# A change to a kernel

A Trainium2 kernel in raw Bass. Each change is traced through the code before it is run; then its result is given, and at the end why.

## The inputs

From the reference program:

~~~python
D_MODEL = 1024
BATCH = 1
SEQ = 256
DEPTH = 1
HEAD_DIM = 64
N_HEADS_MOBA = 8
N_HEADS_FOX = 8
MOBA_WIDTH = N_HEADS_MOBA * HEAD_DIM
FOX_WIDTH = N_HEADS_FOX * HEAD_DIM
MIX_WIDTH = MOBA_WIDTH + FOX_WIDTH
IN_WIDTH = 3 * MOBA_WIDTH + 3 * FOX_WIDTH + N_HEADS_FOX
MOBA_BLOCK = 256
MOBA_TOPK = 3
MOBA_QCHUNK = 64
FOX_QBLOCK = 128
N_BUCKETS = 32
MAX_DISTANCE = 128
N_MEM = 256
XATTN_HEADS = 4
XATTN_HEAD_DIM = D_MODEL // XATTN_HEADS
PEER_HEADS = 8
PEER_NKEYS = 128
PEER_N_EXPERTS = PEER_NKEYS * PEER_NKEYS
PEER_TOPK = 16
PEER_DKEY = 128
PEER_TOKEN_CHUNK = 128
EPS = 1e-6
NEG_INF = -1e30
kernel_name = "hymba_moba_fox_peer_layer"
_drawn_inputs = setup_inputs
def setup_inputs(seed: int = 0) -> dict:
    key = jax.random.key(seed)
    ks = jax.random.split(key, 24)
    nrm = lambda k, shape, s: jax.random.normal(k, shape, jnp.float32) * s
    gain = lambda k, shape: 1.0 + 0.01 * jax.random.normal(k, shape, jnp.float32)
    L = DEPTH
    return {
        "x": nrm(ks[0], (BATCH, SEQ, D_MODEL), 1.0),
        "mem": nrm(ks[1], (BATCH, N_MEM, D_MODEL), 1.0),
        "norm_mix": gain(ks[2], (L, D_MODEL)),
        "w_in": nrm(ks[3], (L, D_MODEL, IN_WIDTH), D_MODEL ** -0.5),
        "b_forget": 2.0 + 0.1 * jax.random.normal(ks[4], (L, N_HEADS_FOX), jnp.float32),
        "rel_bias": nrm(ks[5], (N_BUCKETS, N_HEADS_MOBA), 0.5),
        "g_moba_out": gain(ks[6], (L, MOBA_WIDTH)),
        "g_fox_out": gain(ks[7], (L, FOX_WIDTH)),
        "w_out": nrm(ks[8], (L, MIX_WIDTH, D_MODEL), MIX_WIDTH ** -0.5),
        "norm_xattn": gain(ks[9], (L, D_MODEL)),
        "norm_mem": gain(ks[10], (L, D_MODEL)),
        "w_xq": nrm(ks[11], (L, D_MODEL, D_MODEL), D_MODEL ** -0.5),
        "w_xk": nrm(ks[12], (L, D_MODEL, D_MODEL), D_MODEL ** -0.5),
        "w_xv": nrm(ks[13], (L, D_MODEL, D_MODEL), D_MODEL ** -0.5),
        "w_xo": nrm(ks[14], (L, D_MODEL, D_MODEL), D_MODEL ** -0.5),
        "norm_ffn": gain(ks[15], (L, D_MODEL)),
        "w_peer_query": nrm(ks[16], (L, D_MODEL, PEER_HEADS * PEER_DKEY), D_MODEL ** -0.5),
        "peer_subkeys_1": nrm(ks[17], (L, PEER_HEADS, PEER_NKEYS, PEER_DKEY // 2), (PEER_DKEY // 2) ** -0.5),
        "peer_subkeys_2": nrm(ks[18], (L, PEER_HEADS, PEER_NKEYS, PEER_DKEY // 2), (PEER_DKEY // 2) ** -0.5),
        "peer_expert_down": nrm(ks[19], (L, PEER_N_EXPERTS, D_MODEL), D_MODEL ** -0.5),
        "peer_expert_up": nrm(ks[20], (L, PEER_N_EXPERTS, D_MODEL), PEER_HEADS ** -0.5),
        "norm_final": gain(ks[21], (D_MODEL,)),
    }
def setup_inputs(seed=0):
    import zlib
    import numpy as np
    out = dict(_drawn_inputs(seed))
    spreads = {}
    factors = {'norm_mix': 3.129,
     'g_moba_out': 5.164,
     'g_fox_out': 5.415,
     'norm_xattn': 8.0,
     'norm_mem': 8.0,
     'norm_ffn': 35.944,
     'norm_final': 30.019}
    for name, (base, spread) in spreads.items():
        noise = np.random.default_rng([zlib.crc32(name.encode()), seed]).standard_normal(out[name].shape)
        drawn = base * np.exp(spread * noise) if base else spread * noise
        out[name] = __import__('jax').numpy.asarray(drawn.astype(out[name].dtype))
    for name, factor in factors.items():
        out[name] = (out[name] * factor).astype(out[name].dtype)
    return out
~~~

## The kernel

This version passes the check below. Parts that the changes do not touch are left out, as marked.

~~~python
import math
from contextlib import ExitStack
import numpy as np
import concourse.bass as bass
from concourse import mybir
P = 128
D = 1024
SEQ = 256
T = SEQ // P
M = 256
KC = D // P
HD = 64
NH = 8
BLK = 512
XH_N, XHD = 4, 256
PH, PK = 8, 16
NKEY = 128
N_BUCKETS, MAX_DISTANCE = 32, 128
EPS = 1e-6
NEG = -1e30
W_SLOTS = 6
MEM_SLOT = 5
HC = BLK // 2
NS = 12
DMA_SCRATCH = 4096
NB = 2
SIDE_END = 149
RINGS = ((0, 7), (49, 8), (81, 10), (101, 12), (SIDE_END, 8))
RING = RINGS[-1][1]
FIRST_LOOPED, LOOPED = 11, 4
LAG = 4
SPT = PH * PK
FDIST = 384
GAINS = 40
XH_W = 2 * T * D + GAINS
# ... lines 36 to 49 left out
def hybrid_layer(nc, A, out, bias_scratch):
    f32, i32, u32, f32r = mybir.dt.float32, mybir.dt.int32, mybir.dt.uint32, mybir.dt.float32r
    ALU, ACT, AX = mybir.AluOpType, mybir.ActivationFunctionType, mybir.AxisListType
# ... lines 53 to 57 left out
    SLOT = dict(zip(blocks, (0, 1, 2, 3, 4, 0, 1, 2, 3, 4, 0, 1, 2, 3, 4, MEM_SLOT)))
    NTH = {key: [k for k in blocks if SLOT[k] == SLOT[key]].index(key) + 1 for key in blocks}
    BEFORE = {key: [k for k in blocks if SLOT[k] == SLOT[key]][NTH[key] - 2] for key in blocks if NTH[key] > 1}
    halves = [(name, b, i) for name, b in blocks[:10] for i in range(2)]
    HN = {key: q for q, key in enumerate(halves)}
    def half_job(q):
        name, b, i = halves[q]
        return {"w_xk": ("mK", b, i), "w_xv": ("mV", b, i), "w_in": ("wina" if b in (2, 5) else "winv", b, i)}[name]
    def HN_of(st):
        return HN[({"mK": "w_xk", "mV": "w_xv"}[st[0]], st[1], st[2])]
    def quarters(name, t, i):
        return [(name, t, i, part) for part in range(4)]
    def high(q):
        return [("high", q, 0)] if q < len(halves) else []
    def low(q):
        return [("low", q, 0)] if q < len(halves) else []
    def pair(name, t, p):
        return [(name, t, 2 * p), (name, t, 2 * p + 1)] if p < NH else []
    def whole_pair(t, p, between=()):
        return pair("PT", t, p) + pair("S", t, p + 1) + list(between) + pair("O", t, p)
    W_HALVES = 12
    main = [("first", 0, j) for j in range(4)] + [("second", 0, j) for j in range(2)] + [half_job(0)]
# ... lines 80 to 85 left out
    beside = {3: [("bias", 0, 0), ("f_parts", 0, 0)], 4: [("forget", 0, 0)], 5: [("root_m", 0, 0), ("root_m", 0, 1)],
              6: [("turn", 1, 0), ("fexp", 0, 0)], 7: [("spread", 1, 0)], 8: [("fsum", 0, 0)],
              9: [("m_parts", 0, 0)], 10: [("m_parts", 0, 1)]}
    for q in range(3, W_HALVES):
        ahead = q + 2 if q < W_HALVES - 1 else len(halves)
        main += high(ahead) + [half_job(q)] + low(ahead) + beside.get(q, [])
    fill = sum([quarters(*half_job(q)) for q in range(W_HALVES, len(halves) - 1)], [])
    main += pair("S", 0, 0) + high(W_HALVES + 1)
    late = low(W_HALVES + 1)
    for p in range(NH):
        now = fill[:4 - p % 2]
        fill = fill[len(now):]
        main += now[:2] + pair("PT", 0, p) + pair("S", 0, p + 1)
# ... lines 99 to 102 left out
        main += late + now[2:3] + pair("O", 0, p) + now[3:]
        late = []
        for st in now[2:]:
            if st[3] == 3:
                main += high(HN_of(st) + 2)
                late += low(HN_of(st) + 2)
        main += {4: [("o_out", 0, 0), ("o_root", 0, 0), ("o_scale", 0, 0)],
                 6: [("oT", 0, 0)]}.get(p, [])
    main += late + [("o_out", 0, 1), ("o_root", 0, 1)]
    wout, xq = [quarters("wout", 0, b) for b in range(2)], [quarters("xq", 0, b) for b in range(2)]
    last = quarters(*half_job(len(halves) - 1))
    main += wout[0][:2] + pair("S", 1, 0) + wout[1][:2] + [("o_scale", 0, 1), ("oT", 0, 1)]
    main += whole_pair(1, 0, wout[0][2:3]) + wout[0][3:] + whole_pair(1, 1, wout[1][2:3]) + wout[1][3:]
    main += last[:1] + [("xT", 0, 0)] + last[1:2] + [("xT", 0, 1), ("root_x", 0, 0)]
    main += xq[0][:1] + whole_pair(1, 2, xq[0][1:2]) + [("rstd_x", 0, 0)]
    main += last[2:] + whole_pair(1, 3, xq[0][2:3]) + xq[0][3:]
    main += xq[1][:1] + [("xS", 0, 0)] + xq[1][1:2] + [("xS", 0, 1), ("xnorm", 0, 0)]
    main += xq[1][2:3] + whole_pair(1, 4, [("xPT", 0, 0), ("xnorm", 0, 1)] + xq[1][3:]) + [("xPT", 0, 1), ("xO", 0, 0)]
    main += whole_pair(1, 5, [("xS", 0, 2)]) + [("xO", 0, 1), ("xnorm", 0, 2)]
# ... lines 122 to 141 left out
    HURRIED = (("wq_next", 0, 0), ("sc_next", 0, 0), ("sc_next", 0, 1), ("wq", 0, 0), ("sc", 0, 0), ("sc", 0, 1))
    OWN = ("root_x", "rstd_x", "xnorm", "square_p", "root_p", "rstd_p")
    def after_slot(n, products):
        own = []
        for i, (at, st) in enumerate(slots):
            if products and isinstance(at, tuple):
                own += [(i, st + (part,)) for part, when in enumerate(at) if when == n]
            elif products:
                own += [(i, st + (None,))] if at == n else []
            else:
                last = at[-1] if isinstance(at, tuple) else at
                own += [(i, st)] if (last if st[0] in OWN else last + (1 if st in HURRIED else LAG)) == n else []
        own.sort(key=lambda e: (e[1][0] in ("xPT",), e[0]))
        return [st for _, st in own]
    def buffer(n):
        since, size = [r for r in RINGS if r[0] <= n][-1]
        return (n - since) % size
    def diag_of(n):
        return (n - SIDE_END) % RING if n >= SIDE_END else (n - SIDE_END) % NS
    LOOP_AT = (FIRST_LOOPED - 1) * PK - 10
    LOOP_END = LOOP_AT + LOOPED * PK
    def dot_of(n):
        return LOOP_AT + (n - LOOP_AT) % PK if LOOP_AT <= n < LOOP_END else n
    def users(n):
        return [m for m in range(n) if buffer(m) == buffer(n)]
    FREED_BY = {3: ("wout", 1, 1), 5: ("wout", 1, 0), 7: ("xq", 1, 1), 9: ("xO", 1, XH_N - 1), 11: ("xo", 1, 1)}
    def block_heads(name, t, b):
        if name.endswith("_first"):
            return range(1)
        if name.endswith("_next"):
            return range(1, 2)
        return range(2 if t == 0 and b == 0 else 4 * b, 4 * b + 4)
    TOP = ("keys", "key places", "keys out", "more keys", "more key places", "candidates", "sums", "sum places",
# ... lines 175 to 177 left out
        for j, part in enumerate(TOP):
# ... lines 179 to 185 left out
    def whole(steps, part):
        return [st[:3] for st in steps if len(st) == 3 or st[3] in (None, part)]
# ... lines 188 to 196 left out
    MN = {key: n for n, key in enumerate(m_jobs)}
    VN = {key: n for n, key in enumerate(v_jobs)}
    AN = {key: n for n, key in enumerate(a_jobs)}
    ctx = ExitStack()
    with ctx:
        def sb(name, shape, dt=f32):
            return ctx.enter_context(nc.sbuf_tensor(name, shape, dt))
        def pb(name, shape, dt=f32):
            return ctx.enter_context(nc.psum_tensor(name, shape, dt))
        def sem(name):
            return ctx.enter_context(nc.semaphore(name))
        first = ExitStack()
        with first:
            W_r, SPARE_r, QKVB_r, XH_r, SG_r, diag_r = [
                first.enter_context(nc.sbuf_tensor(name + "_r", shape, f32r))
                for name, shape in (("weights", [P, W_SLOTS, KC * BLK]), ("spare", [P, 4, D]), ("qkvb", [P, 8, D]),
                                    ("x_and_h", [P, XH_W]), ("scaled_gffn", [P, 2, D]), ("diag", [P, NS, P]))]
        W = sb("weights", [P, W_SLOTS, KC * BLK])
        SPARE = sb("spare", [P, 4, D])
        QKVB = sb("qkvb", [P, 8, D])
        XH = sb("x_and_h", [P, XH_W])
        SG = sb("scaled_gffn", [P, 2, D])
        diag = sb("diag", [P, NS, P])
        Q, K = [QKVB[:, 2 * i:2 * i + 2, :].rearrange("p a (c t x) -> p (a c) t x", t=T, x=P) for i in range(2)]
        V = QKVB[:, 4:6, :]
        B = QKVB[:, 6:8, :].rearrange("p a (h x) -> p (a h) x", h=4)
        gcol = XH[:, 2 * D:2 * D + GAINS]
        X = [XH[:, 0:D], XH[:, 3 * D + GAINS:XH_W]]
        HTpage = [XH[:, D:2 * D], XH[:, 2 * D + GAINS:3 * D + GAINS]]
        HT = [h.rearrange("p (c x) -> p c x", c=KC) for h in HTpage]
        KM = sb("mem_k", [P, KC, M])
        VM = sb("mem_v", [P, 2, D])
        XS = SG[:, 0, :]
        XQ = XS[:, :].rearrange("p (c x) -> p c x", c=KC)
        gffn = SG[:, 1, :]
        ident = sb("ident", [P, P])
        FM = sb("fox_mask", [P, SEQ])
        Ssb = sb("s_sb", [P, 2, SEQ])
        spare_row = sb("spare_row", [P, 2 * D])
        both = spare_row[:, 0:D].rearrange("p (a x) -> p a x", a=4)
        Pr, PT = both[:, 0:2, :], both[:, 2:4, :]
        XPr = sb("x_probs", [P, 2, M])
        XPT = sb("x_probs_t", [P, 2, M])
        skT = sb("subkeys_t", [P, PH, NKEY])
        wf = sb("w_forget", [P, KC, NH])
# ... lines 242 to 269 left out
        IDX = sb("expert_idx", [P, 3, PK], i32)
        GATE = sb("gates", [P, 3, PK])
# ... lines 272 to 282 left out
        ROWS = [QKVB[:, 2 * i:2 * i + 2, :].rearrange("p a x -> p (a x)") for i in range(NB)]
# ... lines 284 to 286 left out
        w_query = [of.rearrange("p a x -> p (a x)").rearrange("p (k c) -> p k c", k=KC)
                   for of in (SPARE[:, :, :], QKVB[:, 4:8, :])]
        def wslot(name, b):
            return SLOT[(name, b)]
        def wblk(name, b):
            return W[:, wslot(name, b), :].rearrange("p (k c) -> p k c", k=KC)
        SALL = [XH[:, 0:2 * D], W[:, wslot("w_xq", 1), 0:2 * D]]
        head_scores = FM[:, :]
        QR = [XS[:, :].rearrange("p (h x) -> p h x", h=PH),
              W[:, wslot("w_xq", 0), 0:D].rearrange("p (h x) -> p h x", h=PH)]
        gfin = sb("gfin", [P, D])[:, :]
        spread_of = [XPr[:, w, :] for w in range(2)]
        ones, turned = XPT[:, 0, 0:P], XPT[:, 1, :].rearrange("p (t x) -> p t x", t=T)
        brow = Pr[0:NH, :, :].rearrange("p a x -> p (a x)")[:, 0:FDIST]
        onehot = Ssb[0:N_BUCKETS + 1, :, :].rearrange("p a x -> p (a x)")[:, 0:FDIST]
        YS = X
        WH_r = [SPARE_r[:, 2 * i:2 * i + 2, :].rearrange("p a x -> p (a x)").rearrange("p (k c) -> p k c", k=KC)
# ... lines 304 to 310 left out
        M_cols, ML_r = [of[:, 1, :].rearrange("p (k x) -> p k x", k=KC) for of in (MEMS, MEMS_r)]
        def half_block(q, of):
            wname, b, half = halves[q]
            return of[:, wslot(wname, b), :].rearrange("p (h k c) -> p h k c", h=2, k=KC)[:, half, :, :]
# ... lines 315 to 320 left out
        YP = [y, v_pair]
        HP = [hp, a_pair]
        v_full, v_free = sem("v_full"), sem("v_free")
# ... lines 324 to 329 left out
        ld_sk, ld_rel, ld_wf, ld_gffn, ld_gfin = (sem("ld_sk"), sem("ld_rel"), sem("ld_wf"), sem("ld_gffn"),
                                                  sem("ld_gfin"))
# ... lines 332 to 334 left out
        w_full = [sem(f"w_full{i}") for i in range(W_SLOTS)]
# ... lines 336 to 339 left out
        xs_done = sem("xs_done")
        brow_out, ld_bias = sem("brow_out"), sem("ld_bias")
        table_touched, touch_ready = sem("table_touched"), sem("touch_ready")
        sums_zero = sem("sums_zero")
        fz, fe, fe1, fl, nc_ready = sem("fz"), sem("fe"), sem("fe1"), sem("fl"), sem("nc_ready")
        high_ready, low_ready = sem("high_ready"), sem("low_ready")
        mh_ready, ml_ready, hh_ready, hl_ready = sem("mh_ready"), sem("ml_ready"), sem("hh_ready"), sem("hl_ready")
        p_ready, o_full = sem("p_ready"), sem("o_full")
        o_raw = sem("o_raw")
        xmax, xp = sem("xmax"), sem("xp")
        top_in, top_exp, idx_ready, gate_ready = sem("top_in"), sem("top_e"), sem("idx_ready"), sem("gate_ready")
        row_in = [sem(f"row_in{i}") for i in range(max(size for _, size in RINGS))]
        scores_in, idx_staged, idx_copied, inverse_in = (sem("scores_in"), sem("idx_staged"), sem("idx_copied"),
# ... lines 353 to 361 left out
        def bank_of(key):
            if key in MN:
                return mb[MN[key] % 2]
            return vb[VN[key] % 2] if key in VN else ab[AN[key] % 2]
        def full(key):
            if key in MN:
                return m_full, MN[key] + 1
            return (v_full, VN[key] + 1) if key in VN else (a_full, AN[key] + 1)
        def freed(key):
            if key in MN:
                by_vector = key[0] in ("wout", "mK")
                return (m_added if by_vector else m_free,
                        len([k for k in m_jobs[:MN[key] + 1] if (k[0] in ("wout", "mK")) == by_vector]))
            return (v_free, VN[key] + 1) if key in VN else (a_free, AN[key] + 1)
        roots = [st for st in ordered if st[0] in ("root_m", "root_h", "o_root", "root_x", "root_p")]
        roots += [("root_y", 0, 0)]
        BY_STEPS = [st for st in roots if st[1] == 1 and st[0] in ("root_x", "root_p")] + [("root_y", 0, 0)]
        SUMS = {key: n + 1 for n, key in enumerate(roots)}
        SQ = {key: n + 1 for n, key in enumerate(st for st in roots if st not in BY_STEPS)}
        scales = [st for st in whole(main, 3) + [st for _, st in slots]
                  if st[0] in ("scale_m", "scale_h", "o_scale")]
        XN = {key: n + 1 for n, key in enumerate(scales)}
        SN = {key[1:]: n for n, key in enumerate(st for st in main if st[0] == "S")}
        def col(name, t, i):
            return {"root_m": i, "root_h": 2 + t, "o_root": 4 + 2 * t + i, "root_x": 8 + 2 * t,
                    "root_p": 9 + 2 * t, "root_y": 12}[name]
# ... lines 388 to 390 left out
        LAST = T * SPT - 1
# ... lines 392 to 394 left out
        def rms(name, t):
            return stat[:, col(name, t, 0):col(name, t, 0) + 1]
        MEM = [MEMS[:, 0, m * D:(m + 1) * D] for m in range(2)]
        block = ctx.enter_context(nc.Block())
        @block.sync
        def _(sp):
            def used_up(name, b):
                if name == "w_out":
                    return full(("wout", 1, b))
                return full(half_job(HN[(name, b, 1)]))
            def load_block(name, b):
                key = (name, b)
                if key in BEFORE:
                    sp.wait_ge(*used_up(*BEFORE[key]))
                sp.dma_start(W[:, SLOT[key], :], A[name][b]).then_inc(w_full[SLOT[key]], 16)
            slot, some = SLOT[("w_in", 0)], KC // 2 * HC
            pieces = (XH[:, 2 * D:2 * D + GAINS + 2 * SEQ], HTpage[1][:, 2 * SEQ:4 * SEQ], HTpage[0])
# ... lines 412 to 421 left out
            sp.dma_start(W[:, slot, 2 * some:4 * some], A["w_in"][blocks[1][1]][:, 2 * some:4 * some])\
                .then_inc(w_full[slot], 16)
            load_block(*blocks[2])
            sp.wait_ge(rel_one, 1)
# ... lines 426 to 440 left out
                sp.dma_start(B[:, h, :], toeplitz).then_inc(ld_bias, 16)
            for name, b in (("w_xk", 1), ("w_xv", 0), ("w_xv", 1)):
                load_block(name, b)
            sp.dma_start(skT[:, :, :], A["subkeys_cols"]).then_inc(ld_sk, 16)
            load_block("w_out", 0)
            load_block("w_out", 1)
            sp.wait_ge(*full(("wina", 5, 1)))
            sp.dma_start(gffn[:, :], A["norm_ffn"][0:1, :].broadcast_to([P, D])).then_inc(ld_gffn, 16)
            load_block("w_xq", 0)
            load_block("w_xq", 1)
            sp.wait_ge(*full(("mV", 1, 1)))
            load_block("w_xo", 0)
            load_block("w_xo", 1)
            for b in range(2):
                if b == 1:
                    sp.wait_ge(o_full, 2 * T)
                sp.dma_start(w_query[b].rearrange("p k c -> p (k c)"), A["w_peer_query"][b]).then_inc(ld_query[b], 16)
# ... lines 458 to 467 left out
        def _(pool):
            def link(ins, n):
                ins.then_inc(pool_ch, 1)
                pool.wait_ge(pool_ch, n)
# ... lines 472 to 478 left out
            pool.affine_select(out=FM[:], in_=FM[:], compare_op=ALU.is_ge, fill=NEG, base=P,
                               pattern=[[-1, SEQ]], channel_multiplier=1).then_inc(fm_ready, 1)
            pool.memset(diag_r[:, 0:6, :].bitcast(f32), 0.0).then_inc(sums_zero, 1)
            pool.iota(iota16[:], [[1, PK]], base=0, channel_multiplier=0,
                      allow_small_or_imprecise_dtypes=True).then_inc(io_ready, 1)
# ... lines 484 to 488 left out
            for n in range(T * SPT):
# ... lines 490 to 500 left out
                elif buffer(n) in FREED_BY:
                    pool.wait_ge(*full(FREED_BY[buffer(n)]))
                if n < LAST - 1:
                    pool.indirect_dma_start(ROWS[buffer(n)], None, expert_rows,
# ... lines 505 to 515 left out
        def _(act):
# ... lines 517 to 519 left out
            def square(key, src, junk):
                norm_n[0] += 1
                n = col(*key)
                nc.scalar.activation(junk, src, ACT.Square, scale=D ** -0.5 if key in BY_STEPS else 1.0,
                                     accum_out=stat[:, n:n + 1]).then_inc(sum_done, 1)
            def root(key, src, junk, width):
                square(key, src, junk)
                root_of_sum(key, width)
            def root_of_sum(key, width):
                n = col(*key)
                if key in BY_STEPS:
                    return
                act.wait_ge(sum_done, norm_n[0])
                nc.scalar.activation(stat[:, n:n + 1], stat[:, n:n + 1], ACT.Sqrt, bias=eps[:, 0:1],
                                     scale=1.0 / width).then_inc(sq_done, 1)
            def job(key):
                act.wait_ge(*full(key))
                return bank_of(key)
            def step(name, t, i):
# ... lines 539 to 547 left out
                elif name == "bias":
                    src = job(key)
                    act.copy(brow, src[0:NH, 0:FDIST]).then_inc(a_free, 1)
                    act.wait_ge(a_free, AN[key] + 1)
                    act.dma_start(bias_scratch, brow.unsqueeze(1).broadcast_to([NH, P, FDIST])).then_inc(brow_out, 16)
                elif name == "mV":
                    src = job(key)
# ... lines 555 to 559 left out
                elif name == "m_parts":
                    act.wait_ge(ld_mem_cols, 16)
                    for k in range(4 * i, 4 * i + 4):
                        act.mul(MH_r[:, k, :], M_cols[:, k, :], gcol[:, 24 + k:25 + k]).then_inc(mh_ready, 1)
                elif name == "first":
                    own = slice(2 * i, 2 * i + 2)
                    act.wait_ge(ld_cols[min(i, 2)], 16)
                    for k in range(2 * i, 2 * i + 2):
                        act.mul(HH_r[:, k, :], H_cols[k], gcol[:, k:k + 1]).then_inc(hh_ready, 1)
                    act.wait_ge(w_first[min(i, 2)], 16)
                    act.copy(WH_r[0][:, own, :], half_block(0, W)[:, own, :]).then_inc(first_high, 1)
                elif name == "second":
                    own = slice(4 * i, 4 * i + 4)
                    act.wait_ge(w_full[SLOT[blocks[0]]] if i else w_tail, 16)
                    act.copy(WH_r[1][:, own, :], half_block(1, W)[:, own, :]).then_inc(first_high, 1)
                elif name == "spread":
                    src = job(key)
                    act.copy(spread_of[t], src[:, 0:SEQ]).then_inc(m_free, 1)
                elif name == "high":
                    wname, b, half = halves[t]
                    if t == 2:
                        act.wait_ge(w_second, 16)
                    else:
                        act.wait_ge(w_full[SLOT[(wname, b)]], 16 * NTH[(wname, b)])
                    act.wait_ge(*full(half_job(t - 2)))
                    act.copy(WH_r[t % 2], half_block(t, W)).then_inc(high_ready, 1)
                elif name == "sqrt_table":
                    nc.scalar.activation(stat[:, 15:16], eps[:, 0:1], ACT.Sqrt)
                elif name == "f_parts":
                    act.wait_ge(ld_wf, 32)
                    act.copy(wfh[:, :, :], wf[:, :, :]).then_inc(hh_ready, 1)
                elif name == "fexp":
                    act.wait_ge(fz, 1)
# ... lines 593 to 603 left out
                elif name == "S":
                    n, nk = SN[(t, i)], (t + 1) * P
                    act.wait_ge(v_free, VN[key] + 1)
                    if n >= 2:
                        prev = [k for k, v in SN.items() if v == n - 2][0]
                        act.wait_ge(a_full, AN[("PT",) + prev] + 1)
                    nc.scalar.activation(Pr[:, n % 2, 0:nk], Ssb[:, n % 2, 0:nk], ACT.Exp,
                                         bias=nmx[:, n % 2:n % 2 + 1], scale=-1.0,
                                         accum_out=rsum[:, t, i:i + 1]).then_inc(p_ready, 1)
                elif name == "PT":
                    src, n, nk = job(key), SN[(t, i)], (t + 1) * P
                    act.copy(PT[:, n % 2, 0:nk], src[:, 0:nk]).then_inc(a_free, 1)
                elif name == "o_root":
                    act.wait_ge(o_raw, 2 * t + i + 1)
                    junk = QKVB[:, 1, :] if t else XS
                    root(key, HTpage[t][:, i * BLK:(i + 1) * BLK], junk[:, i * BLK:(i + 1) * BLK], BLK)
                elif name == "root_x":
                    act.wait_ge(*freed(("wout", t, 0)))
                    act.wait_ge(*freed(("wout", t, 1)))
                    root(key, X[t], HTpage[t] if t else XS[:, :], D)
                elif name == "xq":
                    src = job(key)
                    act.mul(XQ[:, 4 * i:4 * i + 4, :], src[:, :].rearrange("p (c x) -> p c x", c=4),
                            XHD ** -0.5).then_inc(freed(key)[0], 1)
                elif name == "xS":
                    n = t * XH_N + i
# ... lines 630 to 664 left out
            def top_softmax(H):
                act.wait_ge(top_in, H + 1)
                nc.scalar.activation(texp[:], tv[:], ACT.Exp, bias=tneg[:, 0:1], scale=rms("root_p", H // PH),
                                     accum_out=tsum[:, 0:1])\
                    .then_inc(top_exp, 1)
# ... lines 670 to 683 left out
            def looped_head(n):
                for H in range(FIRST_LOOPED, FIRST_LOOPED + LOOPED):
                    at = (H - 1) * PK - 10
                    if n == at - 3:
                        act.wait_ge(*freed(("sc", 1, 2 * ((H - PH) // 4) + 1)))
                        act.copy(head_scores, SALL[1][:, (H - PH) * 2 * NKEY:(H - PH + 1) * 2 * NKEY])\
                            .then_inc(scores_in, 1)
                    if n == at + PK + 1:
                        act.wait_ge(inverse_in, H - FIRST_LOOPED + 1)
                        nc.scalar.activation(GATE[:, H % 3, :], texp[:, :], ACT.Copy, scale=tinv[:, 0:1])\
                            .then_inc(gate_ready, 1)
# ... lines 695 to 721 left out
        def _(dve):
            chain = [0]
            def link(ins):
                ins.then_inc(dve_ch, 1)
                chain[0] += 1
                dve.wait_ge(dve_ch, chain[0])
            def job(key):
                dve.wait_ge(*full(key))
                return bank_of(key)
            def rstd(key):
                c = col(*key)
                if key in BY_STEPS:
                    return rsqrt_by_steps(key, stat[:, c:c + 1])
                dve.wait_ge(sq_done, SQ[key])
                link(nc.vector.reciprocal(stat[:, c:c + 1], stat[:, c:c + 1]))
                return stat[:, c:c + 1]
# ... lines 738 to 752 left out
            def gained(key, half, dst, c0):
                src = job(key)
                gain = gcol[:, c0 + 4 * half:c0 + 4 * half + 4].unsqueeze(2).broadcast_to([P, 4, P])
                nc.vector.tensor_tensor(dst[:, 4 * half:4 * half + 4, :],
                                        src[:, :].rearrange("p (c x) -> p c x", c=4),
                                        gain, ALU.mult).then_inc(freed(key)[0], 1)
            def step(name, t, i):
# ... lines 760 to 832 left out
                elif name == "projected" or name == "winv" and HN[("w_in", t, i)] > 1:
                    src, b = job(("winv", t, i)), t
                    dve.wait_ge(*freed(("spread", 0, 0)))
                    lo = (b // 3) * 4 + 2 * i
                    dst = (Q if b % 3 == 0 else K)[:, lo:lo + 2, :, :]
                    nc.vector.scalar_tensor_tensor(
                        out=dst.rearrange("p c t x -> p c (t x)"), in0=src[:, :].rearrange("p (c x) -> p c x", c=2),
                        scalar=HD ** -0.5 if b % 3 == 0 else 1.0,
                        in1=spread_of[0].unsqueeze(1).broadcast_to([P, 2, SEQ]),
                        op0=ALU.mult, op1=ALU.mult).then_inc(v_free, 1)
                elif name == "mK":
                    src = job(key)
                    dve.wait_ge(*freed(("spread", 1, 0)))
                    nc.vector.tensor_tensor(KM[:, 4 * t + 2 * i:4 * t + 2 * i + 2, :],
                                            src[:, :].rearrange("p (c x) -> p c x", c=2),
                                            spread_of[1].unsqueeze(1).broadcast_to([P, 2, M]), ALU.mult)\
                        .then_inc(freed(key)[0], 1)
                elif name == "S":
                    n, nk = SN[(t, i)], (t + 1) * P
# ... lines 852 to 858 left out
                    nc.vector.tensor_tensor_reduce(out=Ssb[:, n % 2, 0:nk], in0=src[:, 0:nk], in1=add,
                                                   scale=-1.0, scalar=3e38, op0=ALU.add, op1=ALU.min,
                                                   accum_out=nmx[:, n % 2:n % 2 + 1]).then_inc(v_free, 1)
                elif name == "o_out":
                    own = slice(i * NH, (i + 1) * NH)
# ... lines 864 to 869 left out
                        rinv[:, t, own].unsqueeze(2).broadcast_to([P, NH, HD]),
                        ALU.mult).then_inc(o_raw, 1)
                elif name == "o_scale":
                    r = rstd(("o_root", t, i))
                    part = HTpage[t][:, i * BLK:(i + 1) * BLK]
                    nc.vector.tensor_scalar(part, part, r, None, ALU.mult).then_inc(xs_done, 1)
                elif name == "oT":
                    gained(key, i, HT[t], 8)
                elif name in ("wout", "xo"):
                    src = job(key)
                    part = X[t][:, i * BLK:(i + 1) * BLK]
                    nc.vector.tensor_tensor(part, src[:, :], part, ALU.add).then_inc(freed(key)[0], 1)
                elif name == "rstd_x":
                    rstd(("root_x", t, 0))
# ... lines 884 to 898 left out
                elif name == "xO":
                    src = job(key)
                    nc.vector.tensor_copy(XQ[:, 2 * i:2 * i + 2, :],
                                          src[:, 0:2 * P].rearrange("p (c x) -> p c x", c=2)).then_inc(v_free, 1)
                elif name == "pT":
                    gained(key, i, HT[t], 32)
            def start_dots():
                dve.wait_ge(*freed(("xq", 0, 1)))
                dve.wait_ge(ld_gffn, 16)
                nc.vector.tensor_tensor(HP[0][:, :], X[0], gffn[:, :], ALU.mult).then_inc(hp_ready, 1)
            top_n = [0]
            def t_mark(ins):
                ins.then_inc(top_ch, 1)
                top_n[0] += 1
                return top_n[0]
            def after(k):
                dve.wait_ge(top_ch, k)
# ... lines 916 to 919 left out
                def experts(ks, nk, nb, skip=0):
                    own = slice(ks.start + skip, ks.stop)
                    after(t_mark(nc.vector.tensor_tensor(
                        hot[:, :, ks, 0:nb], pabf[:, :, ks].unsqueeze(3).broadcast_to([P, 2, nk, nb]),
                        iota16[:, 0:nb].unsqueeze(1).unsqueeze(1).broadcast_to([P, 2, nk, nb]), ALU.is_equal)))
                    after(t_mark(nc.vector.tensor_tensor(
                        hot[:, :, ks, 0:nb], hot[:, :, ks, 0:nb],
                        kf[:, :, 0:nb].unsqueeze(2).broadcast_to([P, 2, nk, nb]), ALU.mult)))
                    after(t_mark(nc.vector.tensor_reduce(picked[:, :, ks], hot[:, :, ks, 0:nb], AX.X, ALU.add)))
                    nc.vector.scalar_tensor_tensor(out=IDX[:, 0, own], in0=picked[:, 0, own], scalar=float(NKEY),
                                                   in1=picked[:, 1, own], op0=ALU.mult, op1=ALU.add)\
                        .then_inc(idx_ready, 1)
# ... lines 932 to 1072 left out
            def static_scores(H):
                return SALL[H // PH][:, (H % PH) * 2 * NKEY:(H % PH + 1) * 2 * NKEY]
            def dot(n, turn=None):
                rows, at = ROWS[buffer(n)][:, 0:D], 16 * (len(users(n)) + 1)
                dve.wait_ge(row_in[buffer(n)], at if turn is None else turn * (16 * PK // RING) + at)
                nc.vector.tensor_tensor_reduce(out=rows, in0=HP[n // SPT][:, :], in1=rows,
                                               scale=1.0, scalar=0.0, op0=ALU.mult, op1=ALU.add,
                                               accum_out=dots[:, dot_of(n):dot_of(n) + 1]).then_inc(dot_done, 1)
            def start_second():
                dve.wait_ge(a_free, len(a_jobs))
                nc.vector.tensor_tensor(HP[1][:, :], X[1], gffn[:, :], ALU.mult).then_inc(hp_ready, 1)
            def finish_first():
                r = rstd(("root_y", 0, 0))
                dve.wait_ge(ld_gfin, 16)
                nc.vector.scalar_tensor_tensor(out=YS[0], in0=YP[0][:, :], scalar=r, in1=gfin,
                                               op0=ALU.mult, op1=ALU.mult).then_inc(out_ready, 1)
# ... lines 1089 to 1146 left out
        def _(pe):
            def bank_for(key):
                before = MN if key in MN else VN if key in VN else AN
                jobs = m_jobs if key in MN else v_jobs if key in VN else a_jobs
                if before[key] >= 2:
                    pe.wait_ge(*freed(jobs[before[key] - 2]))
                return bank_of(key)
            def weights(name, b):
                pe.wait_ge(w_full[SLOT[(name, b)]], 16 * NTH[(name, b)])
                return wblk(name, b)
            def transposes(key, rows, half):
                bank = bank_for(key)
                for c in range(4):
                    k = 4 * half + c
                    ins = nc.tensor.transpose(bank[:, c * P:(c + 1) * P], rows[:, k * P:(k + 1) * P], ident[:, :])
                ins.then_inc(full(key)[0], 1)
            def product(bank, lo, n, lhs, rhs, chunks=KC, some=None):
                for k in some or range(chunks):
                    ins = nc.tensor.matmul(bank[:, lo:lo + n], lhs(k), rhs(k), start=(k == 0), stop=(k == chunks - 1))
                return ins
            def split_product(bank, lo, n, a_high, a_low, b_high, b_low, some=range(KC), begins=True, ends=True):
                for k in some:
                    for p, (a, b) in enumerate(((a_high, b_high), (a_high, b_low), (a_low, b_high))):
                        ins = nc.tensor.matmul(bank[:, lo:lo + n], a(k), b(k),
                                               start=(begins and k == 0 and p == 0),
                                               stop=(ends and k == KC - 1 and p == 2))
                return ins
            def h_high(k):
                return HH_r[:, k, :]
            def h_low(k):
                return HL_r[k]
            def mem_high(k):
                return MH_r[:, k, :]
            def mem_low(k):
                return ML_r[:, k, :]
# ... lines 1182 to 1198 left out
            def first_product(bank):
                w_low, w_high = half_block(0, W_r), WH_r[0]
                for j in range(4):
                    pe.wait_ge(hl_ready, 2 * j + 2)
                    pe.wait_ge(first_low, j + 1)
                    for c in range(2):
                        own = slice(c * P, (c + 1) * P)
                        ins = split_product(bank, c * SEQ, SEQ, lambda k: w_high[:, k, own],
                                            lambda k: w_low[:, k, own], h_high, h_low, range(2 * j, 2 * j + 2),
                                            c == 0, c == 1)
                return ins
            def quarter(part):
                return range(4) if part is None else range(part, part + 1)
            def step(name, t, i, part=None):
# ... lines 1213 to 1239 left out
                elif name in ("winv", "wina"):
# ... lines 1241 to 1247 left out
                    if ends:
                        ins.then_inc(full(key)[0], 1)
                elif name == "S":
                    if SN[(t, i)] == 0:
                        pe.wait_ge(a_free, AN[("wina", 5, 1)] + 1)
                        pe.wait_ge(v_free, VN[("winv", 4, 1)] + 1)
                        pe.wait_ge(nc_ready, 1)
                    nk = (t + 1) * P
# ... lines 1256 to 1278 left out
                elif name == "O":
                    n = SN[(t, i)]
                    pe.wait_ge(a_free, AN[("PT", t, i)] + 1)
                    if t and i % NH == 0:
                        pe.wait_ge(o_raw, 2 * (t - 1) + i // NH + 1)
# ... lines 1284 to 1288 left out
                elif name == "oT":
                    pe.wait_ge(xs_done, XN[("o_scale", t, i)])
                    transposes(key, HTpage[t], i)
                elif name == "wout":
                    w, bank = wblk("w_out", i), bank_of(key)
                    if begins:
                        weights("w_out", i)
                        bank_for(key)
                    for c in quarter(part):
                        if c in (0, 2):
                            pe.wait_ge(*freed(("oT", t, c // 2)))
                        ins = product(bank, 0, BLK, lambda k: HT[t][:, k, :], lambda k: w[:, k, :],
                                      some=range(2 * c, 2 * c + 2))
                    if ends:
                        ins.then_inc(full(key)[0], 1)
                elif name == "xT":
                    pe.wait_ge(*freed(("wout", t, i)))
                    transposes(key, X[t], i)
                elif name == "xq":
                    w, bank = wblk("w_xq", i), bank_of(key)
                    if begins:
                        weights("w_xq", i)
                        pe.wait_ge(v_free, VN[("xT", t, 1)] + 1)
                        bank_for(key)
                    for c in quarter(part):
                        ins = product(bank, c * P, P, lambda k: w[:, k, c * P:(c + 1) * P], lambda k: HT[t][:, k, :])
                    if ends:
                        ins.then_inc(full(key)[0], 1)
                elif name == "xS":
                    pe.wait_ge(*freed(("xq", t, i // 2)))
                    pe.wait_ge(*freed(("mK", i // 2, i % 2)))
                    bank = bank_for(key)
                    product(bank, 0, M, lambda j: XQ[:, 2 * i + j, :], lambda j: KM[:, 2 * i + j, :], 2)\
# ... lines 1322 to 1330 left out
                elif name == "xO":
                    pe.wait_ge(a_free, AN[("xPT", t, i)] + 1)
                    pe.wait_ge(*freed(("mV", i // 2, i % 2)))
                    bank = bank_for(key)
                    for c in range(2):
# ... lines 1336 to 1339 left out
                elif name == "xo":
                    w, bank = wblk("w_xo", i), vb[VN[key] % 2]
                    if begins:
                        weights("w_xo", i)
                        pe.wait_ge(v_free, VN[("xO", t, XH_N - 1)] + 1)
                        bank_for(key)
                    for c in quarter(part):
# ... lines 1347 to 1392 left out
            def y_start(t, b):
                nc.tensor.matmul(YP[t][:, b * BLK:(b + 1) * BLK], ident[:, :], X[t][:, b * BLK:(b + 1) * BLK],
                                 start=True, stop=False)
            def up(n, i, r, t, last):
                pe.wait_ge(diag_done, n + 1)
                for b in range(2):
                    ins = nc.tensor.matmul(YP[t][:, b * BLK:(b + 1) * BLK], diag[:, i, :],
                                           ROWS[r][:, D + b * BLK:D + (b + 1) * BLK], start=False, stop=last)
                ins.then_inc(up_used, 1)
            def flat_up(n):
                up(n, diag_of(n), buffer(n), n // SPT, n % SPT == SPT - 1)
            def warm(products):
                for _ in range(products):
                    nc.tensor.matmul(y[:, 0:P], ident[:, :], ident[:, :], start=True, stop=True)
# ... lines 1407 to 1432 left out
INPUTS = ["x", "mem", "norm_mix", "w_in", "b_forget", "rel_bias", "g_moba_out", "g_fox_out", "w_out", "norm_xattn",
          "norm_mem", "w_xq", "w_xk", "w_xv", "w_xo", "norm_ffn", "w_peer_query", "peer_subkeys_1",
          "peer_subkeys_2", "peer_expert_down", "peer_expert_up", "norm_final"]
def kernel(**inputs):
# ... lines 1437 to 1444 left out
    def columns(a):
        return np.ascontiguousarray(a.T.reshape(KC, P, -1).transpose(1, 0, 2))
    def weight_blocks(w, halves):
        k, c = w.shape[0] // P, BLK // halves
        parts = w.reshape(k, P, w.shape[1] // BLK, halves, c).transpose(2, 1, 3, 0, 4)
        return np.ascontiguousarray(parts.reshape(w.shape[1] // BLK, P, k * BLK))
# ... lines 1451 to 1465 left out
    for key, a in arrays.items():
        aps[key[3:]] = nc.dram_tensor(key, a.shape, mybir.dt.from_np(a.dtype), kind="ExternalInput").ap()
    out = nc.dram_tensor("out", (1, SEQ, D), mybir.dt.float32, kind="ExternalOutput").ap()
    bias_scratch = nc.dram_tensor("bias_scratch", (NH, P, FDIST), mybir.dt.float32).ap()
# ... lines 1470 to 1473 left out
~~~

## The check

Each version is built for the chip and then run in the instruction-level simulator with its race detector on. The run must end, and the outputs must be finite and agree with the reference within bounds. A version can fail by a data race, a semaphore race, a deadlock, NaN or inf, wrong values, a read of memory that it has not written, or a refusal by the build. The simulator fills memory that was never written with NaN and refuses most reads of bytes that still belong to an earlier tile.

## Change 1, to the kernel above

~~~diff
--- before.py
+++ after.py
@@ -89,6 +89,9 @@
     for q in range(3, W_HALVES):
         ahead = q + 2 if q < W_HALVES - 1 else len(halves)
         main += high(ahead) + [half_job(q)] + low(ahead) + beside.get(q, [])
+    out_parts = [(b, 2 * half + c) for half in range(2) for b in range(2) for c in range(2)]
+    def out_split(n):
+        return [("out_high", n, 0), ("out_low", n, 0)]
     fill = sum([quarters(*half_job(q)) for q in range(W_HALVES, len(halves) - 1)], [])
     main += pair("S", 0, 0) + high(W_HALVES + 1)
     late = low(W_HALVES + 1)
@@ -106,13 +109,14 @@
             if st[3] == 3:
                 main += high(HN_of(st) + 2)
                 late += low(HN_of(st) + 2)
-        main += {4: [("o_out", 0, 0), ("o_root", 0, 0), ("o_scale", 0, 0)],
-                 6: [("oT", 0, 0)]}.get(p, [])
+        main += {4: [("o_out", 0, 0), ("o_root", 0, 0), ("o_scale", 0, 0)] + out_split(0), 5: out_split(1),
+                 6: [("oT", 0, 0)] + out_split(2), 7: out_split(3)}.get(p, [])
     main += late + [("o_out", 0, 1), ("o_root", 0, 1)]
     wout, xq = [quarters("wout", 0, b) for b in range(2)], [quarters("xq", 0, b) for b in range(2)]
     last = quarters(*half_job(len(halves) - 1))
-    main += wout[0][:2] + pair("S", 1, 0) + wout[1][:2] + [("o_scale", 0, 1), ("oT", 0, 1)]
-    main += whole_pair(1, 0, wout[0][2:3]) + wout[0][3:] + whole_pair(1, 1, wout[1][2:3]) + wout[1][3:]
+    main += wout[0][:2] + pair("S", 1, 0) + [("o_scale", 0, 1)] + out_split(4) + wout[1][:2] + [("oT", 0, 1)] + out_split(5)
+    main += pair("PT", 1, 0) + pair("S", 1, 1) + out_split(6) + wout[0][2:3] + pair("O", 1, 0) + wout[0][3:] + out_split(7)
+    main += whole_pair(1, 1, wout[1][2:3]) + wout[1][3:]
     main += last[:1] + [("xT", 0, 0)] + last[1:2] + [("xT", 0, 1), ("root_x", 0, 0)]
     main += xq[0][:1] + whole_pair(1, 2, xq[0][1:2]) + [("rstd_x", 0, 0)]
     main += last[2:] + whole_pair(1, 3, xq[0][2:3]) + xq[0][3:]
@@ -207,16 +211,18 @@
             return ctx.enter_context(nc.semaphore(name))
         first = ExitStack()
         with first:
-            W_r, SPARE_r, QKVB_r, XH_r, SG_r, diag_r = [
+            W_r, SPARE_r, QKVB_r, XH_r, SG_r, diag_r, spare_row_r, gfin_r = [
                 first.enter_context(nc.sbuf_tensor(name + "_r", shape, f32r))
                 for name, shape in (("weights", [P, W_SLOTS, KC * BLK]), ("spare", [P, 4, D]), ("qkvb", [P, 8, D]),
-                                    ("x_and_h", [P, XH_W]), ("scaled_gffn", [P, 2, D]), ("diag", [P, NS, P]))]
+                                    ("x_and_h", [P, XH_W]), ("scaled_gffn", [P, 2, D]), ("diag", [P, NS, P]),
+                                    ("spare_row", [P, 2 * D]), ("gfin", [P, D]))]
         W = sb("weights", [P, W_SLOTS, KC * BLK])
         SPARE = sb("spare", [P, 4, D])
         QKVB = sb("qkvb", [P, 8, D])
         XH = sb("x_and_h", [P, XH_W])
         SG = sb("scaled_gffn", [P, 2, D])
         diag = sb("diag", [P, NS, P])
+        spare_row, gfin = sb("spare_row", [P, 2 * D]), sb("gfin", [P, D])[:, :]
         Q, K = [QKVB[:, 2 * i:2 * i + 2, :].rearrange("p a (c t x) -> p (a c) t x", t=T, x=P) for i in range(2)]
         V = QKVB[:, 4:6, :]
         B = QKVB[:, 6:8, :].rearrange("p a (h x) -> p (a h) x", h=4)
@@ -232,7 +238,6 @@
         ident = sb("ident", [P, P])
         FM = sb("fox_mask", [P, SEQ])
         Ssb = sb("s_sb", [P, 2, SEQ])
-        spare_row = sb("spare_row", [P, 2 * D])
         both = spare_row[:, 0:D].rearrange("p (a x) -> p a x", a=4)
         Pr, PT = both[:, 0:2, :], both[:, 2:4, :]
         XPr = sb("x_probs", [P, 2, M])
@@ -294,7 +299,12 @@
         head_scores = FM[:, :]
         QR = [XS[:, :].rearrange("p (h x) -> p h x", h=PH),
               W[:, wslot("w_xq", 0), 0:D].rearrange("p (h x) -> p h x", h=PH)]
-        gfin = sb("gfin", [P, D])[:, :]
+        OH_r, OL_r = [of.rearrange("p (k x) -> p k x", k=KC) for of in (XH_r[:, D:2 * D], SG_r[:, 0, :])]
+        out_pages = [of.rearrange("p (k c) -> p k c", k=2) for of in
+                     (spare_row_r[:, D:2 * D], gfin_r[:, :], SG_r[:, 1, :], XH_r[:, 2 * D + GAINS:3 * D + GAINS])]
+        def out_block(n, of):
+            b, c = out_parts[n]
+            return of[:, wslot("w_out", b), :].rearrange("p (k c) -> p k c", k=KC)[:, 2 * c:2 * c + 2, :]
         spread_of = [XPr[:, w, :] for w in range(2)]
         ones, turned = XPT[:, 0, 0:P], XPT[:, 1, :].rearrange("p (t x) -> p t x", t=T)
         brow = Pr[0:NH, :, :].rearrange("p a x -> p (a x)")[:, 0:FDIST]
@@ -343,6 +353,7 @@
         sums_zero = sem("sums_zero")
         fz, fe, fe1, fl, nc_ready = sem("fz"), sem("fe"), sem("fe1"), sem("fl"), sem("nc_ready")
         high_ready, low_ready = sem("high_ready"), sem("low_ready")
+        out_high, out_low, out_used, oh_ready = sem("out_high"), sem("out_low"), sem("out_used"), sem("oh_ready")
         mh_ready, ml_ready, hh_ready, hl_ready = sem("mh_ready"), sem("ml_ready"), sem("hh_ready"), sem("hl_ready")
         p_ready, o_full = sem("p_ready"), sem("o_full")
         o_raw = sem("o_raw")
@@ -444,10 +455,12 @@
             sp.dma_start(skT[:, :, :], A["subkeys_cols"]).then_inc(ld_sk, 16)
             load_block("w_out", 0)
             load_block("w_out", 1)
-            sp.wait_ge(*full(("wina", 5, 1)))
-            sp.dma_start(gffn[:, :], A["norm_ffn"][0:1, :].broadcast_to([P, D])).then_inc(ld_gffn, 16)
             load_block("w_xq", 0)
             load_block("w_xq", 1)
+            for b in range(2):
+                sp.wait_ge(*full(("wout", 0, b)))
+                sp.dma_start(W[:, SLOT[("w_out", b)], :], A["w_out"][b]).then_inc(w_full[SLOT[("w_out", b)]], 16)
+            sp.dma_start(gffn[:, :], A["norm_ffn"][0:1, :].broadcast_to([P, D])).then_inc(ld_gffn, 16)
             sp.wait_ge(*full(("mV", 1, 1)))
             load_block("w_xo", 0)
             load_block("w_xo", 1)
@@ -583,6 +596,14 @@
                         act.wait_ge(w_full[SLOT[(wname, b)]], 16 * NTH[(wname, b)])
                     act.wait_ge(*full(half_job(t - 2)))
                     act.copy(WH_r[t % 2], half_block(t, W)).then_inc(high_ready, 1)
+                elif name == "out_high":
+                    b = out_parts[t][0]
+                    act.wait_ge(w_full[SLOT[("w_out", b)]], 16 * NTH[("w_out", b)])
+                    if t >= 4:
+                        act.wait_ge(out_used, t - 3)
+                    elif t >= 2:
+                        act.wait_ge(*full(("wina", 5, 1)))
+                    act.copy(out_pages[t % 4], out_block(t, W)).then_inc(out_high, 1)
                 elif name == "sqrt_table":
                     nc.scalar.activation(stat[:, 15:16], eps[:, 0:1], ACT.Sqrt)
                 elif name == "f_parts":
@@ -873,6 +894,22 @@
                     r = rstd(("o_root", t, i))
                     part = HTpage[t][:, i * BLK:(i + 1) * BLK]
                     nc.vector.tensor_scalar(part, part, r, None, ALU.mult).then_inc(xs_done, 1)
+                elif name == "out_low":
+                    dve.wait_ge(out_high, t + 1)
+                    nc.vector.tensor_tensor(out_block(t, W_r), out_block(t, W), out_pages[t % 4].bitcast(f32),
+                                            ALU.subtract).then_inc(out_low, 1)
+                elif name == "oT" and t == 0:
+                    src = job(key)
+                    gain = gcol[:, 8 + 4 * i:12 + 4 * i].unsqueeze(2).broadcast_to([P, 4, P])
+                    nc.vector.tensor_tensor(OH_r[:, 4 * i:4 * i + 4, :], src[:, :].rearrange("p (c x) -> p c x", c=4),
+                                            gain, ALU.mult).then_inc(oh_ready, 1)
+                    dve.wait_ge(oh_ready, i + 1)
+                    for c in range(4):
+                        k = 4 * i + c
+                        ins = nc.vector.scalar_tensor_tensor(out=OL_r[:, k, :], in0=src[:, c * P:(c + 1) * P],
+                                                             scalar=gcol[:, 8 + k:9 + k], in1=OH_r[:, k, :].bitcast(f32),
+                                                             op0=ALU.mult, op1=ALU.subtract)
+                    ins.then_inc(v_free, 1)
                 elif name == "oT":
                     gained(key, i, HT[t], 8)
                 elif name in ("wout", "xo"):
@@ -1292,9 +1329,21 @@
                 elif name == "wout":
                     w, bank = wblk("w_out", i), bank_of(key)
                     if begins:
-                        weights("w_out", i)
+                        if t:
+                            pe.wait_ge(w_full[SLOT[("w_out", i)]], 16 * (NTH[("w_out", i)] + 1))
                         bank_for(key)
-                    for c in quarter(part):
+                    if t == 0:
+                        n = out_parts.index((i, part))
+                        w_low, w_high = out_block(n, W_r), out_pages[n % 4]
+                        if part % 2 == 0:
+                            pe.wait_ge(*freed(("oT", t, part // 2)))
+                        pe.wait_ge(out_low, n + 1)
+                        ins = split_product(bank, 0, BLK, lambda k: OH_r[:, k, :], lambda k: OL_r[:, k, :],
+                                            lambda k: w_high[:, k % 2, :], lambda k: w_low[:, k % 2, :],
+                                            range(2 * part, 2 * part + 2))
+                        if part < 2:
+                            ins.then_inc(out_used, 1)
+                    for c in quarter(part) if t else []:
                         if c in (0, 2):
                             pe.wait_ge(*freed(("oT", t, c // 2)))
                         ins = product(bank, 0, BLK, lambda k: HT[t][:, k, :], lambda k: w[:, k, :],
~~~

### Trace

1. Hunks in order.
 - `out_parts` and `out_split(n)` name eight weight pieces, each with an `out_high` and `out_low` step.
 - `main` gains splits 0 to 7. `o_scale(0,1)` moves ahead of `wout[1][:2]`, and `whole_pair(1,0)` is written out.
 - `spare_row_r` and `gfin_r` aliases are added, and their f32 tensors move.
 - Views `OH_r`, `OL_r`, `out_pages` and `out_block` are added, with semaphores `out_high`, `out_low`, `out_used` and `oh_ready`.
 - SP moves the `gffn` load and reloads both `w_out` blocks.
 - ACT gains `out_high`. DVE gains `out_low` and a separate `oT` for t=0.
 - PE runs `wout` t=0 as split products; t=1 waits for the reload.

2. Aliases. Do `_r` and f32 tensors share addresses? The first stack allocates weights, spare, qkvb, x_and_h, scaled_gffn, diag, spare_row, gfin, then closes. The f32 calls repeat that order and those shapes, with 4-byte elements in both. The new pair is [P,2048] and [P,1024] in each list. Addresses agree, and the f32 total is unchanged, since both tensors only moved.

3. Piece indices. `out_parts` is (0,0),(0,1),(1,0),(1,1),(0,2),(0,3),(1,2),(1,3). Piece 0 is k=0,1 of block 0; piece 3 is k=2,3 of block 1; piece 7 is k=6,7 of block 1. A piece is [P,2,512], and a page of 1024 floats viewed as (k c) with k=2 is [P,2,512]. PE uses `range(2*part, 2*part+2)` with `k % 2`, so part 3 reads indices 0 and 1 for k=6,7. Shapes and indices agree.

4. Page reuse. `act.wait_ge(out_used, t - 3)` waits 1,2,3,4 for n=4..7. PE reaches parts below 2 as wout(0,0,0), (0,0,1), (0,1,0), (0,1,1), giving values 1..4 for pieces 0..3. Piece 4 rewrites page 0 after piece 0; piece 7 rewrites page 3 after piece 3. The DVE read of each page precedes the PE use through `pe.wait_ge(out_low, n + 1)`. Reuse is ordered.

5. First use of the pages. Page 2 (`SG_r[:,1]`) and page 3 (HTpage[1]) held data of the input products. Piece 2 waits `full(("wina", 5, 1))`, the same wait that formerly guarded the gffn load. The 12 halves before `W_HALVES` precede `S(0,0)` on PE, and ACT reaches piece 2 after the exponentials of t=0, so other w_in readers are past too. Page 0 is the upper half of `spare_row`; `Pr` and `PT` occupy only 0:D. Page 1 is gfin, whose load line is left out, as is any early user of the upper spare row. The printed reader of gfin waits `ld_gfin`; placement of the load cannot be settled here.

6. Last use of the pages. Does `o_out(1,0)` overwrite page 3 too early? Piece 7 is read at `wout[1][3:]`, before `whole_pair(1,2)`. The output of the last four heads of that half must come from later PE products, and the Trainium skill (TensorE) says matmuls complete in program order. A wait on those products covers page 3; the exact wait line is left out. The `gffn` DMA onto page 2 follows waits on full(wout,0,0) and full(wout,0,1), the latter after piece 6. Rows gathered into spare_row must already follow the last `PT` use, which is later than piece 4.

7. OH and OL. Does `OL_r` in XS collide with the junk of `o_root`? `o_root(0,i)` writes XS[512i:512i+512], then its square root feeds `o_scale(0,i)`, which feeds the transpose and `oT(0,i)`. Each half is therefore overwritten only after its junk write, and the other half is disjoint. The next writer, `root_x(0)`, waits freed(wout,0,0) and freed(wout,0,1), DVE additions after both products. `OH_r` lies in HTpage[0], the place the old `HT[0]` used. `xT` writes there only after its transposes, which PE issues behind all the t=0 `wout` products, and matmuls complete in order, so its overwrite is late enough.

8. DVE `oT`. Gain columns are 8+4i to 12+4i, as in `gained(..., 8)`. `oh_ready` is waited at i+1, so OL reads a completed OH; the Trainium skill (VectorE) warns that DRAIN alone does not make a same-engine read after write safe, and this wait supplies the order. `v_free` rises once, on the last of four FIFO instructions, keeping the VN count. One PSUM tensor input per instruction and a [P,1] scalar are legal. Outputs are SBUF f32r and inputs are bitcast to f32.

9. In-place low part. `out_low` writes W_r = W - page, elementwise over the same piece, after `out_high` ≥ n+1 has shown the ACT copy read it. Other pieces are disjoint. Both SBUF inputs begin at partition 0.

10. Weight reload. Could the reload hit unread halves? Slot b is rewritten only after full(wout,0,b), and that product needs all four pieces of block b: 0,1,4,5 or 2,3,6,7. The semaphore goes from 16*NTH to 16*(NTH+1) only then, after every `out_high` wait at 16*NTH passed. Thus two DMAs on one semaphore are never in flight together. PE t=1 waits the extra 16 before reading the f32 block. Gathers into those slots are freed by wout(1,b), later still.

11. Accumulation. `start` holds only for k=0, p=0, in part 0; `stop` only for k=7, p=2. The two blocks interleave in separate `mb` banks, as m jobs alternate by parity. Products are high*high, high*low, low*high. Dropping low*low leaves a small error, the form the first products use.

12. Deadlock by queues. ACT piece 4 waits out_used 1; PE wout(0,0,0) needs oT(0,0) freed and out_low 1, both from the first pass. DVE `out_low(4)` precedes `oT(0,1)` and waits out_high 5, which ACT issues after S(1,0), S(1,1). PE issues those S products before wout[1][:2]. Piece 6 needs out_used 3, from wout(0,1,0), which PE runs ahead of oT(0,1); piece 7 needs 4. PE's wout(0,0,2) needs oT(0,1) and out_low 5, both placed earlier. No cycle forms.

13. SP queue. w_xq loads wait on halves consumed in pass 0. The queue advances.

14. Weighing. No printed line leads to a failure. The riskiest access is the reload of `w_out` over the low parts, closed by `sp.wait_ge(*full(("wout", 0, b)))` and the t=1 wait at NTH+1. The residual risk is the unseen gfin load or early spare_row use, which would be a data race. The forecast is a pass.

Verdict before the run: it passes the check (chance of passing: 77 in 100).

### Result

The version passed the check. It also gave the right result on a Trainium2 chip.

## Why change 1 passed

A near version failed with a data race:

~~~text
PsumBankConflict: PSUM bank conflict (core 0): DVE READ(v_bank) and the earlier Activation READ(v_bank) both use PSUM bank 1, partitions 0-31, and nothing orders them: the earlier instruction is Activation instruction #106 and engine DVE is only synchronized with Activation instructions through #103.
Prior Instruction I-1427 : ACT Activation out=[dt.float32r@x_and_h_r_set+1408:[[4136, 128], [1, 128]]] in=[dt.float32@v_bank_set+896:[[1024, 128], [1, 128]], 0, dt.float32@x_and_h_set+2059:[[4136, 128], [1, 1]], 0] func=ActivationFunctionType.Identity  update:S[oh_ready]++1
[cut]
~~~

From that version to this one:

~~~diff
--- before.py
+++ after.py
@@ -605,9 +605,4 @@
                         act.wait_ge(*full(("wina", 5, 1)))
                     act.copy(out_pages[t % 4], out_block(t, W)).then_inc(out_high, 1)
-                elif name == "oT" and t == 0:
-                    src = job(key)
-                    for c in range(4):
-                        k = 4 * i + c
-                        act.mul(OH_r[:, k, :], src[:, c * P:(c + 1) * P], gcol[:, 8 + k:9 + k]).then_inc(oh_ready, 1)
                 elif name == "sqrt_table":
                     nc.scalar.activation(stat[:, 15:16], eps[:, 0:1], ACT.Sqrt)
@@ -906,7 +901,10 @@
                 elif name == "oT" and t == 0:
                     src = job(key)
+                    gain = gcol[:, 8 + 4 * i:12 + 4 * i].unsqueeze(2).broadcast_to([P, 4, P])
+                    nc.vector.tensor_tensor(OH_r[:, 4 * i:4 * i + 4, :], src[:, :].rearrange("p (c x) -> p c x", c=4),
+                                            gain, ALU.mult).then_inc(oh_ready, 1)
+                    dve.wait_ge(oh_ready, i + 1)
                     for c in range(4):
                         k = 4 * i + c
-                        dve.wait_ge(oh_ready, k + 1)
                         ins = nc.vector.scalar_tensor_tensor(out=OL_r[:, k, :], in0=src[:, c * P:(c + 1) * P],
                                                              scalar=gcol[:, 8 + k:9 + k], in1=OH_r[:, k, :].bitcast(f32),
~~~

The easiest place to break is the new `oT` step for t=0, which reads one PSUM bank twice: once for `OH_r` and again for `OL_r`. In this version both reads are on DVE. `tensor_tensor` writes the high part, `dve.wait_ge(oh_ready, i + 1)` makes it complete, and four `scalar_tensor_tensor` instructions reread the bank. Only the last raises `v_free`, so PE cannot refill the bank early.

In the near version ACT made the high part in four `act.mul` reads, and DVE waited only `oh_ready, k + 1`. The message's ACT instruction reads `v_bank` at element 896. Bank 1 starts at 512, so this is column 384, c=3, and its output at 1408 = 1024 + 384 is k=3. DVE was synchronized only through #103, three instructions before #106, so its read is likely the c=0 one. Columns differ, but the bank and partitions 0-31 are the same. The message states the failure; the PSUM page gives the rule that two engines may not access one bank and quadrant at once, reads against reads included. Moving the high part to DVE leaves no second engine reading that bank.

The trace in hindsight. The forecast was right. Step 8 comes closest: it covers the `oh_ready` read after write and the single `v_free`, but it never asks which engines read the bank, which is the fault of the near version. Step 14 ranked the `w_out` reload riskiest instead; steps 4 and 10 close page reuse and the reload correctly.

Step 8, "inputs are bitcast to f32": only `OH_r[:, k, :]` is bitcast; `src` and `gcol` are f32 tensors already.

Steps 5 and 6 rested on left-out lines: the gfin load, early spare_row users, the wait of `o_out`. The spare_row gather claim was a guess. The simulator pass settles that those accesses do not race there; the chip run shows a right result.

To carry over. When a change derives a second value from the same PSUM bank and quadrant, check which engine makes each read: either one engine makes them all, or the second is ordered after the first engine's last read of that bank and quadrant, not only after the read of its own columns.
